# A change to a kernel

A Trainium2 kernel in Tile. Each change is traced through the code before it is run; then its result is given, and at the end why.

## The inputs

From the reference program:

~~~python
D_MODEL = 1024
BATCH = 1
SEQ = 1024
DEPTH = 1
DEC_BATCH = 1
DEC_SEQ = 512
PAST_LEN = 128
HEAD_DIM = 128
N_Q_HEADS = 8
N_KV_HEADS = 2
GROUP = N_Q_HEADS // N_KV_HEADS
Q_WIDTH = N_Q_HEADS * HEAD_DIM
KV_WIDTH = N_KV_HEADS * HEAD_DIM
WINDOW = 128
BLOCK = 128
ROT_DIM = HEAD_DIM // 4
ROPE_THETA = 500000.0
NEG_BIG = -1e30
LRU_WIDTH = 1280
LRU_BLOCKS = 10
LRU_BLOCK_DIM = LRU_WIDTH // LRU_BLOCKS
CONV_WIDTH = 4
CONV_PAD_LEFT = 2
LRU_C = 8.0
N_DIRS = 2
D_FF = ((8 * D_MODEL // 3 + 255) // 256) * 256
EPS = 1e-6
IN_WIDTH = Q_WIDTH + 2 * KV_WIDTH + 2 * LRU_WIDTH + 2 * D_MODEL
kernel_name = "hybrid_swa_rglru_parallel_encoder"
_drawn_inputs = setup_inputs
def setup_inputs(seed: int = 0) -> dict:
    key = jax.random.key(seed)
    ks = jax.random.split(key, 24)
    f32 = jnp.float32
    def nrm(k, shape, fan_in):
        return jax.random.normal(k, shape, f32) * (fan_in ** -0.5)
    def gain(k):
        return 1.0 + 0.05 * jax.random.normal(k, (DEPTH, D_MODEL), f32)
    a0 = jax.random.uniform(ks[12], (DEPTH, N_DIRS, LRU_WIDTH), f32, 0.9, 0.999)
    sig = a0 ** (1.0 / LRU_C)
    lam = jnp.log(sig) - jnp.log1p(-sig)
    return {
        "x_prompt": jax.random.normal(ks[0], (BATCH, SEQ, D_MODEL), f32),
        "x_sample": jax.random.normal(ks[1], (DEC_BATCH, DEC_SEQ, D_MODEL), f32),
        "norm_mix_pre": gain(ks[2]),
        "w_in": nrm(ks[3], (DEPTH, D_MODEL, IN_WIDTH), D_MODEL),
        "attn_sink": 0.5 * jax.random.normal(ks[4], (DEPTH, N_Q_HEADS), f32),
        "conv_w": nrm(ks[5], (DEPTH, CONV_WIDTH, LRU_WIDTH), CONV_WIDTH),
        "conv_b": 0.02 * jax.random.normal(ks[6], (DEPTH, LRU_WIDTH), f32),
        "lru_w_a": nrm(ks[7], (DEPTH, N_DIRS, LRU_BLOCKS, LRU_BLOCK_DIM, LRU_BLOCK_DIM), LRU_BLOCK_DIM),
        "lru_b_a": 0.02 * jax.random.normal(ks[8], (DEPTH, N_DIRS, LRU_WIDTH), f32),
        "lru_w_i": nrm(ks[9], (DEPTH, N_DIRS, LRU_BLOCKS, LRU_BLOCK_DIM, LRU_BLOCK_DIM), LRU_BLOCK_DIM),
        "lru_b_i": 0.02 * jax.random.normal(ks[10], (DEPTH, N_DIRS, LRU_WIDTH), f32),
        "lru_lambda": lam,
        "w_attn_proj": nrm(ks[13], (DEPTH, Q_WIDTH, D_MODEL), Q_WIDTH),
        "w_rec_proj": nrm(ks[14], (DEPTH, LRU_WIDTH, D_MODEL), LRU_WIDTH),
        "w_out": nrm(ks[15], (DEPTH, D_MODEL, D_MODEL), D_MODEL),
        "norm_mix_post": gain(ks[16]),
        "norm_ffn_pre": gain(ks[17]),
        "w_ffn_in": nrm(ks[18], (DEPTH, D_MODEL, 2 * D_FF), D_MODEL),
        "w_ffn_out": nrm(ks[19], (DEPTH, D_FF, D_MODEL), D_FF),
        "norm_ffn_post": gain(ks[20]),
    }
def setup_inputs(seed=0):
    import zlib
    import numpy as np
    out = dict(_drawn_inputs(seed))
    spreads = {}
    factors = {'attn_sink': 8.0, 'lru_b_a': 8.0, 'lru_b_i': 8.0}
    for name, (base, spread) in spreads.items():
        noise = np.random.default_rng([zlib.crc32(name.encode()), seed]).standard_normal(out[name].shape)
        drawn = base * np.exp(spread * noise) if base else spread * noise
        out[name] = __import__('jax').numpy.asarray(drawn.astype(out[name].dtype))
    for name, factor in factors.items():
        out[name] = (out[name] * factor).astype(out[name].dtype)
    return out
~~~

## The kernel

This version passes the check below. Parts that the changes do not touch are left out, as marked.

~~~python
from contextlib import ExitStack
import numpy as np
import concourse.bass as bass
import concourse.tile as tile
from concourse import mybir
from concourse._compat import with_exitstack
F32 = mybir.dt.float32
F32R = mybir.dt.float32r
I32 = mybir.dt.int32
AF = mybir.ActivationFunctionType
ALU = mybir.AluOpType
PSUM = bass.MemoryType.PSUM
DRAM = bass.MemoryType.DRAM
D = 1024
KD = 8
T = 1536
CH = 512
SEQS = ((0, 1024), (1024, 512))
NB = 12
HD = 128
NQ = 8
NKV = 2
GRP = 4
NL = 10
FF = 2816
KF = 22
EPS = 1e-6
SCALE = 1.0 / float(np.sqrt(128.0))
NEG = -1e30
BLK_SEQ = [(0, 8)] * 8 + [(8, 12)] * 4
O_CONVW, O_CONVB, O_BA, O_BI, O_LAM = 0, 40, 50, 70, 90
O_NPRE, O_NPOST, O_NFFN, O_NFPOST, O_SINK = 110, 118, 126, 134, 142
NPAR = 150
# ... lines 34 to 37 left out
    def __init__(self, t, bank=False):
        self.t, self.bank = t, bank
        self.w, self.r = (0.0, None), (0.0, None)
        self.stage, self.free, self.ok = None, True, False
        self.home, self.stale = None, False
    def last(self):
        return max(self.w[0], self.r[0])
class Op:
    def __init__(self, eng, n, fn, reads, writes):
        self.eng, self.n, self.fn, self.reads, self.writes = eng, n, fn, reads, writes
        self.two = len(reads) > 1 and not any(b.bank for b in reads)
class Ring:
    def __init__(self, bufs):
        self.bufs = list(bufs)
        for b in self.bufs:
            b.home = self
    def take(self):
        while not self.bufs:
            yield lambda: self.bufs
        self.bufs.sort(key=Buf.last)
        return self.bufs.pop(0)
    def put(self, b):
        assert b not in self.bufs
        self.bufs.append(b)
class Slot(Buf):
    def __init__(self, pool, tag, shape, types):
        self.pool, self.tag, self.shape, self.types, self.n = pool, tag, shape, types, 0
        super().__init__(self.tile(0))
        self.fo = False
    def tile(self, i):
        self.n += 1
        return self.pool.tile(self.shape, self.types[i], name=f"{self.tag}_{self.n}", tag=self.tag)
    def fresh(self):
        if self.stale:
            self.t, self.stale = self.tile(0), False
    def halves(self):
        yield lambda: self.free
        t, self.free, self.stale = self.tile(1), False, True
        self.parts = [Buf(t[:, j, :]) for j in range(2)]
        for b in self.parts:
            b.w, b.r, b.home = self.w, self.r, self
        return list(self.parts)
    def put(self, b):
        self.parts.remove(b)
        self.w, self.r = max(self.w, b.w, key=lambda x: x[0]), max(self.r, b.r, key=lambda x: x[0])
        self.free = not self.parts
def give(b):
    b.home.put(b)
def get(queue):
    while not queue:
        yield lambda: queue
    return queue.pop(0)
class Sched:
    RATE = {"E": (0.0, 2258.0), "V": (0.155, 960.0), "P": (0.23, 420.0), "A": (0.18, 1200.0)}
    def __init__(self, engines):
        self.engines, self.t = engines, dict.fromkeys(engines, 0.0)
        self.wire, self.programs, self.steps = 0.0, [], 0
    def spawn(self, gen, rank):
        self.programs.append([gen, rank, None])
    def head(self, p):
        while True:
# ... lines 99 to 104 left out
            try:
                p[2] = next(p[0])
            except StopIteration:
                self.programs.remove(p)
                return None
    def start(self, op, eng):
        def seen(x):
            return x[0] if x[1] == eng else x[0] + 0.1
        return max([self.t[eng]] + [seen(b.w) for b in op.reads]
                   + [max(seen(b.w), seen(b.r)) for b in op.writes])
    def end(self, op, eng, at):
        d = self.RATE[eng][0] + op.n / self.RATE[eng][1]
        if eng == "V" and op.two and "P" in self.t:
            d += min(max(self.t["P"] - at, 0.0), 2 * d) / 2
        return at + d
    def place(self, op):
        if op.eng != "VP":
            return self.start(op, op.eng), op.eng
        v, p = self.start(op, "V"), self.start(op, "P")
        return (p, "P") if self.end(op, "P", p) < self.end(op, "V", v) else (v, "V")
    def run(self):
        while self.programs:
# ... lines 127 to 139 left out
            if eng == "S":
                self.t["S"] = at + 0.4
                self.wire = max(self.wire, at + 1.3) + op.n * 512 / 300e3
                end = self.wire + 0.7
            else:
                end = self.t[eng] = self.end(op, eng, at)
            for b in op.reads:
# ... lines 147 to 151 left out
def layer(ctx, tc, xT, par, w_z, w_v, w_g, w_pa, w_prA, w_prB, w_o, w_fi, w_foA, w_foB, rope, cst, yT):
    nc = tc.nc
    pe, act, dve, pool, sp = nc.tensor, nc.scalar, nc.vector, nc.gpsimd, nc.sync
    ctx.enter_context(tc.manual_schedule())
    def f32(ap):
        return ap.bitcast(F32)
    dram = ctx.enter_context(tc.tile_pool(name="dram", bufs=1, space=DRAM))
    qsp = [dram.tile([128, T], F32, name=f"qsp{h}", tag=f"qsp{h}") for h in range(NQ)]
    ksp = [dram.tile([128, T], F32, name=f"ksp{h}", tag=f"ksp{h}") for h in range(NKV)]
    vsp = dram.tile([128, NB, 256], F32, name="vsp", tag="vsp")
    rsp = [dram.tile([128, T], F32, name=f"rsp{h}", tag=f"rsp{h}") for h in range(NL)]
    gsp = [dram.tile([128, T], F32, name=f"gsp{h}", tag=f"gsp{h}") for h in range(16)]
    asp = [[dram.tile([128, GRP, CH], F32, name=f"asp{h}_{c}", tag=f"asp{h}_{c}") for c in range(3)]
           for h in range(NKV)]
    const = ctx.enter_context(tc.tile_pool(name="const", bufs=1))
    P_ = const.tile([128, NPAR], F32, name="par")
    ones = const.tile([128, 128], F32, name="ones")
    dve.memset(ones, 1.0)
    lru = const.tile([128, 4, 20], F32, name="lru")
    negc, halfc = lru[:, 0, :], lru[:, 1, :]
    eps_t = const.tile([128, 1], F32, name="eps_t")
    dve.memset(eps_t, EPS)
    def rstd_from(ps, out, t, evac=None):
        act.activation(out, ps, AF.Abs_reciprocal_sqrt, bias=eps_t, scale=1.0 / D)
        if evac:
            act.activation(evac[0], evac[1], AF.Copy, scale=evac[2])
        dve.scalar_tensor_tensor(out=t, in0=ps, scalar=D * EPS, in1=out, op0=ALU.add, op1=ALU.mult)
        dve.scalar_tensor_tensor(out=t, in0=t, scalar=-0.5 / D, in1=out, op0=ALU.mult, op1=ALU.mult)
        dve.scalar_tensor_tensor(out=out, in0=t, scalar=1.5, in1=out, op0=ALU.add, op1=ALU.mult)
    def softplus_const(pl):
        def t(nm):
            return pl.tile([128, 20], F32, name=nm, bufs=1)
        ay, kf, f, e, w, w2, p, r = (t(x) for x in ("ay", "kf", "fr", "ee", "ww", "w2", "pp", "rr"))
        ki = pl.tile([128, 20], I32, name="ki", bufs=1)
# ... lines 186 to 223 left out
    wp = ctx.enter_context(tc.tile_pool(name="wp", bufs=1))
    sides = {}
    def wpair(nm):
        t = wp.tile([128, 2, 1024], F32R, name=nm, tag="w", bufs=3)
        return t[:, 0, :], t[:, 1, :]
    def split(x, hi, lo, eng):
        act.activation(hi, x, AF.Copy)
        eng.tensor_tensor(out=lo, in0=x, in1=f32(hi), op=ALU.subtract)
    class Stream:
        def __init__(self, specs):
            self.specs, self.raws, self.hls = specs, {}, {}
            self.nl = self.ns = self.i = 0
        def load_to(self, j):
            while self.nl < min(j, len(self.specs)):
                src = self.specs[self.nl][0]
                n = src.shape[1]
                r = wp.tile([128, 1024], F32, name=f"wr{self.nl}", tag="wraw", bufs=3)
                sp.dma_start(r[:, :n], src)
                self.raws[self.nl] = r[:, :n]
                self.nl += 1
        def split_to(self, j):
            while self.ns < min(j, len(self.specs)):
                self.load_to(self.ns + 1)
                _, alloc, eng = self.specs[self.ns]
                x = self.raws.pop(self.ns)
                n = x.shape[1]
                hi, lo = alloc(f"w{self.ns}")
                split(x, hi[:, :n], lo[:, :n], eng)
                self.hls[self.ns] = (hi, lo)
                self.ns += 1
        def next(self, ls=2):
            self.split_to(self.i + 1)
            w = self.hls.pop(self.i)
            self.i += 1
            self.ahead(ls)
            return w
        def ahead(self, ls=2):
            self.split_to(self.i + ls)
            self.load_to(self.ns + 3)
    def mm3(ps, ws, rhs, start=True, stop=True):
        for _ in mm3_steps(ps, ws, rhs, start, stop):
            pass
    def mm3_steps(ps, ws, rhs, start=True, stop=True):
        n = len(ws)
        for k, (wh, wl) in enumerate(ws):
            xh, xl = rhs[k]
            pe.matmul(ps, wh, xh, start=start and k == 0, stop=False)
            pe.matmul(ps, wh, xl, start=False, stop=False)
            pe.matmul(ps, wl, xh, start=False, stop=stop and k == n - 1)
            yield
    def wk(w, nk=8, m=128):
        return [(w[0][:, k * m:(k + 1) * m], w[1][:, k * m:(k + 1) * m]) for k in range(nk)]
    ZK, ZQ, ZRX, ZRG, ZGA = 0, 2, 10, 20, 30
    cpools = {}
    def bpair(nm):
        t = b0.tile([128, 2, 1024], F32R, name=nm, tag="bw", bufs=1)
        return t[:, 0, :], t[:, 1, :]
    specs = [(w_v[j], wpair, pool) for j in range(2)] + [(w_z[ZK], wpair, pool), (w_z[ZK + 1], bpair, pool)]
    specs += [(w_z[ZQ + j], wpair, pool) for j in range(NQ)]
    for n in range(NL):
        specs += [(w, wpair, pool) for w in [w_z[ZRX + n]] + [w_g[i] for i in range(n - 1, n) if n] + [w_z[ZRG + n]]]
    specs += [(w_z[ZGA], wpair, pool), (w_g[NL - 1], wpair, pool)]
    specs += [(w_z[ZGA + j], wpair, pool) for j in range(1, 16)]
    specs += [(w_prB[0][:, :1024], wpair, pool), (w_prB[0][:, 1024:], wpair, pool)]
    ws = Stream(specs)
    top = ctx.enter_context(tc.tile_pool(name="top", bufs=1, side="right"))
    top.tile([128, 104], F32, name="top")
    hp_cm = tc.tile_pool(name="hp", bufs=1, side="right")
    hp = hp_cm.__enter__()
    cs = hp.tile([128, 512], F32, name="cst")
    ident = cs[:, 0:128]
    mask = cs[:, 128:512]
    X1 = [hp.tile([128, 2, CH], F32, name=f"x1_{k}", tag=f"h{k}_2") for k in range(0, KD, 2)]
    H = [[hp.tile([128, 2, CH], F32R, name=f"h{k}_{c}", tag=f"h{k}_{c}") for k in range(KD)] for c in range(2)]
    def hs(c, lo=0, hi=CH):
        return [(H[c][k][:, 0, lo:hi], H[c][k][:, 1, lo:hi]) for k in range(KD)]
    b0_cm = tc.tile_pool(name="b0", bufs=2, reuse_waits="tile")
    b0 = b0_cm.__enter__()
    ps0_cm = tc.tile_pool(name="ps0", bufs=7, space=PSUM)
    ps0 = ps0_cm.__enter__()
    xs, xp = {}, {}
    def load_x(c, k0, k1, t0=0, t1=CH):
        for k in range(k0, k1, 2):
            if (c, k) not in xp:
                xp[c, k] = X1[k // 2] if c == 1 else b0.tile([128, 2, CH], F32, name=f"x{c}_{k}", tag="x", bufs=4)
                xs[c, k], xs[c, k + 1] = xp[c, k][:, 0, :], xp[c, k][:, 1, :]
            sp.dma_start(xp[c, k][:, :, t0:t1],
                         xT[k * 128:(k + 2) * 128, c * CH + t0:c * CH + t1].rearrange("(a p) t -> p a t", p=128))
    load_x(0, 0, KD, 0, 256)
    ws.load_to(2)
    sp.dma_start(P_, par)
    load_x(0, 0, KD, 256, CH)
    ws.load_to(4)
    load_x(1, 0, KD)
    rope_t = b0.tile([32, 2, 1024], F32, name="rope_t", bufs=1)
    sp.dma_start(rope_t, rope)
    sp.dma_start(cs, cst)
    def sq_tile(c, k):
        return b0.tile([128, CH], F32, name=f"sq{c}_{k}", tag="sq", bufs=3)
    def stats_steps(c, t0=0, t1=CH):
        acc = b0.tile([128, CH], F32, name=f"acc{c}_{t0}", tag="acc")[:, t0:t1]
        sq = None
        for k in range(KD + 1):
            if k > 1:
                dve.tensor_tensor(out=acc, in0=acc, in1=sq, op=ALU.add)
            if k < KD:
                sq = sq_tile(c, k)[:, t0:t1] if k else acc
                act.activation(sq, xs[c, k][:, t0:t1], AF.Square)
            yield acc
    def stats_in(c):
        *_, acc = stats_steps(c)
        return acc
    def st_tile(c):
        return ps0.tile([128, CH], F32, name=f"pst{c}", tag="st", bufs=1)
    def rstd_of(c, ps, n):
        rstd = b0.tile([128, CH], F32, name=f"rstd{c}", tag="rstd")[:, :n]
        rstd_from(ps[:, :n], rstd, b0.tile([128, CH], F32, name=f"nt{c}", tag="nt", bufs=1)[:, :n])
        return rstd
    def rstd_in(c, acc, n=CH):
        ps = st_tile(c)
        pe.matmul(ps[:, :n], ones, acc, start=True, stop=True)
        return rstd_of(c, ps, n)
    def norm_steps(c, rstd, t0=0, t1=CH, engs=(pool, dve, pool)):
        for k in range(KD + 1):
            if k < KD:
                hf = b0.tile([128, CH], F32, name=f"hf{c}_{k}", tag="hf", bufs=3)[:, :t1 - t0]
                dve.scalar_tensor_tensor(out=hf, in0=xs[c, k][:, t0:t1], scalar=P_[:, O_NPRE + k:O_NPRE + k + 1],
                                         in1=rstd, op0=ALU.mult, op1=ALU.mult)
            if k > 0:
                hi, lo = H[c][k - 1][:, 0, t0:t1], H[c][k - 1][:, 1, t0:t1]
                split(prev, hi, lo, engs[k % len(engs)])
            prev = hf
            yield
    def norm_in(*a, **kw):
        for _ in norm_steps(*a, **kw):
            pass
    def rope_copy(ps, n=CH):
        st = b0.tile([128, CH], F32, name="qst", tag="qst", bufs=6)[:, :n]
        act.activation(st, ps[:, :n], AF.Copy)
        return st
    def rope_store(st, dst, t0, n=CH):
        sw = b0.tile([32, CH], F32, name="qsw", tag="qsw", bufs=1)[:, :n]
        p0 = t0 % 1024
        dve.stream_shuffle(sw, st[0:32, :], mask=list(range(16, 32)) + list(range(16)))
        dve.tensor_tensor(out=sw, in0=sw, in1=rope_t[:, 1, p0:p0 + n], op=ALU.mult)
        dve.tensor_tensor(out=st[0:32, :], in0=st[0:32, :], in1=rope_t[:, 0, p0:p0 + n], op=ALU.mult)
        dve.tensor_tensor(out=st[0:32, :], in0=st[0:32, :], in1=sw, op=ALU.add)
        pool.dma_start(dst[:, t0:t0 + n], st)
    def v_blocks(*bs):
        xr = []
# ... lines 374 to 376 left out
        ps = [ps0.tile([128, 256], F32, name=f"psv{b}", tag="z") for b in bs]
# ... lines 378 to 380 left out
        for p, b in zip(ps, bs):
            st = b0.tile([128, 256], F32, name="vst", tag="vst", bufs=3)
            act.activation(st, p, AF.Copy)
            act.dma_start(vsp[:, b, :], st)
    def k_evac(ps, t0, n):
        st = [rope_copy(ps[j], n) for j in range(2)]
        yield
        for j in range(2):
            rope_store(st[j], ksp[j], t0, n)
        yield
    def k_parts(t0, n):
        ps = [ps0.tile([128, CH], F32, name=f"psk{j}_{t0}", tag="z") for j in range(2)]
        c, o = t0 // CH, t0 % CH
        yield from zip(*(mm3_steps(ps[j][:, :n], wk(wkq[j]), hs(c, o, o + n)) for j in range(2)), strict=True)
        yield k_evac(ps, t0, n)
    *_, acc = stats_steps(0, 0, 256)
    rstd = rstd_in("0a", acc, 256)
    wvt = [ws.next(0) for _ in range(2)]
    wkq = []
    for k, (_, acc) in enumerate(zip(norm_steps(0, rstd, 0, 256, (dve, dve)), stats_steps(0, 256, CH), strict=True)):
        if k in (2, 4):
            wkq.append(ws.next(0))
    st1 = stats_steps(1)
    for _ in range(4):
        next(st1)
    v_blocks(0, 1)
    for k, evac in enumerate(k_parts(0, 256)):
# ... lines 408 to 415 left out
    for k, evac in enumerate(k_parts(256, 256)):
        if k == 2:
            rstd = rstd_in(1, acc)
            for i, _ in enumerate(norm_steps(1, rstd)):
                if i % 2 and i > 2:
                    next(st2)
    evac1 = evac
    for _, evac in zip(range(KD + 1), k_parts(CH, CH), strict=True):
        pass
    *_, acc = st2
    next(evac0)
    next(evac1)
    H.append([hp.tile([128, 2, CH], F32R, name=f"h{k}_2", tag=f"h{k}_2") for k in range(KD)])
    v_blocks(4, 5)
    rstd = rstd_in(2, acc)
    next(evac)
    norm_in(2, rstd)
    next(evac0)
    next(evac1)
    list(evac)
    v_blocks(6, 7)
    v_blocks(8, 9, 10, 11)
    ws.ahead(2)
    for evac in k_parts(2 * CH, CH):
        pass
    list(evac)
    softplus_const(b0)
    for dst in qsp:
        w = ws.next()
        for c in range(3):
            ps = ps0.tile([128, CH], F32, name=f"psq{c}", tag="z")
# ... lines 447 to 450 left out
    la_cm = tc.tile_pool(name="la", bufs=1, reuse_waits="tile")
    la = la_cm.__enter__()
    psA_cm = tc.tile_pool(name="psA", bufs=8, space=PSUM, reuse_waits="tile")
    psA = psA_cm.__enter__()
    rx = la.tile([128, 2048], F32, name="rx")
    pool.memset(rx[:, 0:2], 0.0)
    pool.memset(rx[:, 1026:1028], 0.0)
    pool.memset(rx[:, 1540:1541], 0.0)
    RXC = (2, 514, 1028)
    RXS = ((0, 0, 1024), (1026, 1024, 512))
    def products(nm, n, w):
        for c in range(3):
            ps = psA.tile([128, CH], F32, name=f"{nm}{n}_{c}", tag="z")
            mm3(ps, wk(w), hs(c))
            yield c, ps
    def conv(n):
        xc = la.tile([128, T], F32, name=f"xc{n}", tag="xc")
        xh = la.tile([128, T], F32R, name=f"xh{n}", tag="xh")
        xl = la.tile([128, T], F32R, name=f"xl{n}", tag="xl")
# ... lines 470 to 481 left out
    def chain_gates(n, w, xc, xh, xl):
        R, I = {}, {}
        for d in range(2):
            for j, (nm, dic, off) in enumerate((("r", R, O_BA), ("i", I, O_BI)), 2 * d):
                dic[d] = la.tile([128, T], F32, name=f"{nm}{n}_{d}", tag=f"{nm}{d}")
                for c in range(3):
                    ps = psA.tile([128, CH], F32, name=f"pg{n}_{j}_{c}", tag="z")
                    mm3(ps, [(w[0][:, j * 128:(j + 1) * 128], w[1][:, j * 128:(j + 1) * 128])],
                        [(xh[:, c * CH:(c + 1) * CH], xl[:, c * CH:(c + 1) * CH])])
                    act.activation(dic[d][:, c * CH:(c + 1) * CH], ps, AF.Sigmoid,
                                   bias=P_[:, off + d * NL + n:off + d * NL + n + 1])
            dve.tensor_tensor(out=I[d], in0=I[d], in1=xc, op=ALU.mult)
        return R, I
    def chain_coeffs(n, R, I):
        S = {}
        for d in range(2):
            S[d] = la.tile([128, T], F32, name=f"s{n}_{d}", tag=f"s{d}")
            act.activation(S[d], R[d], AF.Tanh, scale=halfc[:, d * NL + n:d * NL + n + 1])
        for d in range(2):
            act.activation(R[d], R[d], AF.Exp, scale=negc[:, d * NL + n:d * NL + n + 1])
        for d in range(2):
            act.activation(S[d], S[d], AF.Sqrt)
        return S
    def chain_scan(n, R, I, S):
        for d in range(2):
            dve.tensor_tensor(out=I[d], in0=I[d], in1=S[d], op=ALU.mult)
            dve.scalar_tensor_tensor(out=I[d], in0=R[d], scalar=1.0, in1=I[d], op0=ALU.add, op1=ALU.mult)
        for d in range(2):
            for s0, sl in SEQS:
                o, a, u = (x[:, s0:s0 + sl] for x in (S[d], R[d], I[d]))
                if d == 1:
                    o, a, u = o[:, ::-1], a[:, ::-1], u[:, ::-1]
                dve.tensor_tensor_scan(out=o, data0=a, data1=u, initial=0.0, op0=ALU.mult, op1=ALU.add)
    def chain_out(n, S, gel, eng=pool):
        eng.tensor_tensor(out=S[0], in0=S[0], in1=S[1], op=ALU.add)
        eng.tensor_tensor(out=gel, in0=S[0], in1=gel, op=ALU.mult)
        pool.dma_start(rsp[n], gel)
    xs_n, gels = None, {}
    for n in range(NL):
        for c, ps in list(products("prx", n, ws.next())):
            act.activation(rx[:, RXC[c]:RXC[c] + CH], ps, AF.Copy)
        if n:
            R, I = chain_gates(n - 1, ws.next(), *xs_n)
            S = chain_coeffs(n - 1, R, I)
        prg = list(products("prg", n, ws.next()))
        xs_n = conv(n)
        gels[n] = la.tile([128, T], F32, name=f"gel{n}", tag="gel", bufs=3)
        for c, ps in prg:
            act.activation(gels[n][:, c * CH:(c + 1) * CH], ps, AF.Gelu_apprx_tanh)
        if n:
            chain_scan(n - 1, R, I, S)
            chain_out(n - 1, S, gels.pop(n - 1))
    def gates():
        for j in range(16):
            w = ws.next()
            for c in range(3):
                ps = cpools["zps"](f"pgt{j}_{c}")
                for _ in mm3_steps(ps, wk(w), hs(c)):
                    yield
                st = cpools["zst"](f"gst{j}_{c}")
                act.activation(st, ps, AF.Copy)
                pool.dma_start(gsp[j][:, c * CH:(c + 1) * CH], st)
    ga = gates()
    cpools["zps"] = lambda nm: psA.tile([128, CH], F32, name=nm, tag="z")
    cpools["zst"] = lambda nm: la.tile([128, CH], F32, name=nm, tag="gel", bufs=3)
    ZA = 50
    for i in range(24):
        next(ga)
    R, I = chain_gates(NL - 1, ws.next(), *xs_n)
    S = chain_coeffs(NL - 1, R, I)
    for i in range(24, 48):
        next(ga)
    chain_scan(NL - 1, R, I, S)
    for i in range(48, ZA):
        next(ga)
    chain_out(NL - 1, S, gels.pop(NL - 1), dve)
    psA_cm.__exit__(None, None, None)
    la_cm.__exit__(None, None, None)
    b1_cm = tc.tile_pool(name="b1", bufs=2, reuse_waits="tile")
    b1 = b1_cm.__enter__()
    ps1_cm = tc.tile_pool(name="ps1", bufs=1, space=PSUM, reuse_waits="tile")
    ps1 = ps1_cm.__enter__()
    psz_cm = tc.tile_pool(name="psz", bufs=3, space=PSUM, reuse_waits="tile")
    psz = psz_cm.__enter__()
    CHB = [(0, 5), (3, 8), (8, 12)]
    GROUPS = [(kv, c) for c in range(3) for kv in range(2)]
    LD_AT = ((1, "s", 1), (1, "p", 1), (2, "t", 1), (2, "s", 2), (3, "p", 0), (3, "p", 2), (0, "t", 1))
    def att_load(kv, c):
        b_lo, b_hi = CHB[c]
        nb = b_hi - b_lo
        def load(nm, src):
            r = b1.tile([128, 640], F32, name=f"{nm}{kv}{c}", tag="braw", bufs=2)
            n = src.shape[1] * (src.shape[2] if len(src.shape) > 2 else 1)
            sp.dma_start(r[:, :n] if len(src.shape) == 2 else r[:, :n].rearrange("p (b d) -> p b d", d=128), src)
            return r[:, :n]
        def qsrc(g):
            return qsp[kv * GRP + g][:, c * CH:(c + 1) * CH]
        def q_split(g):
            qh = b1.tile([128, 2, CH], F32R, name=f"qh{kv}{c}{g}", tag="qh", bufs=6)
            split(qr[g], qh[:, 0, :], qh[:, 1, :], dve)
            qs.append(qh)
        qr, qs = [], []
        vr = load("vr", vsp[:, b_lo:b_hi, kv * 128:(kv + 1) * 128])
        qr.append(load("qr0", qsrc(0)))
        yield
        vh = b1.tile([128, 2, 640], F32R, name=f"vh{kv}{c}", tag="vh", bufs=2)
        split(vr, vh[:, 0, :nb * 128], vh[:, 1, :nb * 128], dve)
        qr.append(load("qr1", qsrc(1)))
        yield
        q_split(0)
        kr = load("kr", ksp[kv][:, b_lo * 128:b_hi * 128])
        yield
        q_split(1)
        qr.append(load("qr2", qsrc(2)))
        yield
        kh = b1.tile([128, 2, 640], F32R, name=f"kh{kv}{c}", tag="kh", bufs=1)
        split(kr, kh[:, 0, :nb * 128], kh[:, 1, :nb * 128], dve)
        qr.append(load("qr3", qsrc(3)))
        yield
        q_split(2)
# ... lines 602 to 604 left out
    def att_scores(kv, c, b, d, out):
# ... lines 606 to 609 left out
        sm = b1.tile([128, 4, 8], F32, name=f"sm{kv}{b}", tag="sm", bufs=4)[:, :, :GRP]
        Ps = []
        for g in range(GRP):
            ps = ps1.tile([128, 384], F32, name=f"pss{kv}{b}{g}", tag="s", bufs=2)
# ... lines 614 to 618 left out
            p = b1.tile([128, 384], F32, name=f"p{kv}{b}{g}", tag="p", bufs=5)
# ... lines 620 to 634 left out
    def att_trans(kv, c, b, w0, w1, Ps, d, out):
        pts = []
        for j in range(w1 - w0):
            pt = ps1.tile([128, 512], F32, name=f"pt{kv}{b}{j}", tag="t", bufs=2)
            for g in range(GRP):
                pe.transpose(pt[:, g * 128:(g + 1) * 128], Ps[g][:, j * 128:(j + 1) * 128], ident)
            p2 = b1.tile([128, 2, 512], F32R, name=f"p2{kv}{b}{j}", tag="p2", bufs=3)
            act.activation(p2[:, 0, :], pt, AF.Copy)
            dve.tensor_tensor(out=p2[:, 1, :], in0=pt, in1=f32(p2[:, 0, :]), op=ALU.subtract)
            pts.append(p2)
            yield
        out.append((kv, c, b, w0, w1, pts, d))
    def att_pv(kv, c, b, w0, w1, pts, d):
        ps = ps1.tile([128, 512], F32, name=f"po{kv}{b}", tag="o", bufs=1)
        vh = d["v"]
        o = w0 - d["b_lo"]
        for _ in mm3_steps(ps, [(vh[:, 0, o + j, :], vh[:, 1, o + j, :]) for j in range(w1 - w0)],
                           [(p[:, 0, :], p[:, 1, :]) for p in pts]):
            yield
        st = b1.tile([128, GRP, 128], F32, name=f"ast{kv}{b}", tag="ast", bufs=2)
        act.activation(st, ps.rearrange("p (g q) -> p g q", q=128), AF.Copy)
        pool.dma_start(asp[kv][c][:, :, (b - 4 * c) * 128:(b - 4 * c + 1) * 128], st)
    def attention():
        d = None
        ld = att_load(*GROUPS[0])
        for _ in range(7):
            d = next(ld)
            yield
        s1 = None
        for i, (kv, c) in enumerate(GROUPS):
            for b in range(4 * c, 4 * c + 4):
                def steps(gen, kind, b=b - 4 * c):
                    nonlocal ld, d
                    for x, _ in enumerate(gen):
                        if (b, kind, x) == (1, "s", 1) and i + 1 < len(GROUPS):
                            ld = att_load(*GROUPS[i + 1])
                        if (b, kind, x) in LD_AT and ld:
                            d = next(ld) or d
                        yield
                o1, o2 = [], []
# ... lines 675 to 682 left out
                if o2:
                    yield from steps(att_pv(*o2[0]), "p")
                else:
                    yield from range(2)
        o2 = []
        yield from att_trans(*s1, o2)
        yield from att_pv(*o2[0])
    at = attention()
    A_STEPS = 7 + 6 * 16 + 68 + 68 + 3
    Z0, Z_STEPS = 90, 13 * 24
    A_FIRST = (51, 62, 66, 71, 76, 81, 86)
    cpools["zps"] = lambda nm: psz.tile([128, CH], F32, name=nm, tag="z")
    cpools["zst"] = lambda nm: b1.tile([128, CH], F32, name=nm, tag="gst", bufs=2)
    ia = 0
    for i in range(ZA, Z0):
        next(ga)
        if i in A_FIRST:
            next(at)
            ia += 1
    for i in range(Z_STEPS - Z0):
        next(ga)
        while (ia - 7) * (Z_STEPS - Z0) < (i + 1) * (A_STEPS - 7) and ia < A_STEPS:
            next(at, None)
            ia += 1
    for _ in at:
        pass
    b1_cm.__exit__(None, None, None)
    pre_cm = tc.tile_pool(name="pre", bufs=1, reuse_waits="tile")
    pre = ctx.enter_context(pre_cm)
    SLOT = ([128, 2, CH], (F32R, F32))
    B = [Slot(pre, f"bo{i}", *SLOT) for i in range(8)]
    A = {i: Slot(pre, f"ao{i}", *SLOT) for i in range(18, 28)}
    pre2_cm = tc.tile_pool(name="pre2", bufs=1, reuse_waits="tile")
    pre2 = pre2_cm.__enter__()
    def ar_src(c, k):
        return asp[k // GRP][c][:, k % GRP, :] if k < NQ else rsp[k - NQ][:, c * CH:(c + 1) * CH]
    raws, n_split = [], 0
    cpools["zst"] = lambda nm: pre2.tile([128, CH], F32, name=nm, tag="gst", bufs=2)
    def ar_load():
        k = (len(raws) + 8) % 18
        r = pre2.tile([128, CH], F32, name=f"arr{k}", tag="arr", bufs=4)
        sp.dma_start(r, ar_src(2, k))
        raws.append((k, r))
    for i in range(3 * 24):
        next(ga, None)
        if i % 4 == 0:
            while len(raws) < min(18, i // 4 + 3):
                ar_load()
        if i % 4 == 3:
            k, r = raws[n_split]
            u = (B[k] if k < 8 else A[10 + k]).t
            split(r, u[:, 0, :], u[:, 1, :], dve)
            n_split += 1
# ... lines 736 to 741 left out
    cp = ctx.enter_context(tc.tile_pool(name="cp", bufs=1, side="right", reuse_waits="tile"))
    psC = ctx.enter_context(tc.tile_pool(name="psC", bufs=1, space=PSUM, reuse_waits="tile"))
    for i in range(18):
        A[i] = Slot(cp, f"ao{i}", *SLOT)
    S = Sched({"E": pe, "V": dve, "P": pool, "A": act, "S": sp})
    for b in [A[i] for i in range(18, 28)] + B:
        b.stage, b.free = "pre", False
    def f32ring(nm, n):
        return Ring([Buf(cp.tile([128, CH], F32, name=f"{nm}{i}")) for i in range(n)])
    CO, HB, LD, TA, TB, NM, TW = (f32ring(nm, n) for nm, n in
                              (("co", 4), ("hb", 2), ("ld", 2), ("ta", 4), ("tb", 2), ("nm", 3), ("tw", 2)))
    PS = Ring([Buf(psC.tile([128, CH], F32, name=f"bk{i}"), True) for i in range(8)])
    def dtiles(nm, n, cs_=range(3)):
        return {(m, c): Buf(dram.tile([128, CH], F32, name=f"{nm}{m}_{c}", tag=f"{nm}{m}_{c}"))
                for m in range(n) for c in cs_}
# ... lines 757 to 759 left out
    def load(dst, src, ap=None, n=CH):
        if isinstance(src, Buf):
            yield lambda: src.ok
            return (yield Op("S", n, lambda e: e.dma_start(dst.t[:, :n], src.t), [src], [dst]))
        yield Op("S", n, lambda e: e.dma_start(dst.t[:, :n], src), [], [dst])
    def store(dst, src, ap=None):
        if isinstance(dst, Buf):
            yield Op("S", CH, lambda e: e.dma_start(dst.t, src.t), [src], [dst])
            dst.ok = True
        else:
            yield Op("S", CH, lambda e: e.dma_start(dst, src.t), [src], [])
    def actv(out, in_, func, R, W, n=CH, **kw):
        yield Op("A", n, lambda e: e.activation(out, in_, func, **kw), R, W)
    def tt(out, a, b, op, R, W, eng="V", n=CH):
        yield Op(eng, n, lambda e: e.tensor_tensor(out=out, in0=a, in1=b, op=op), R, W)
    def hi(x, xap, s, n=CH):
        yield from actv(s.t[:, 0, :n], xap, AF.Copy, [x], [s], n)
    def lo(x, xap, s, n=CH, eng="VP"):
        yield from tt(s.t[:, 1, :n], xap, f32(s.t[:, 0, :n]), ALU.subtract, [x, s], [s], eng, n)
    SEQ = [("Bpr", m) for m in range(KD)] + [("Bpa", m) for m in range(KD)]
# ... lines 780 to 785 left out
    QUADS = {"Apa": w_pa, "Awo": w_o}
    def raw_of(kind, i):
        if kind in ("Bpa", "Bwo"):
            return [(w_pa if kind == "Bpa" else w_o)[i]]
        if kind in QUADS:
            return [QUADS[kind][2 * i], QUADS[kind][2 * i + 1]]
# ... lines 792 to 802 left out
    RAW, SR = None, None
    rawq, SQ = [], []
    def wload():
        for kind, i in SEQ[1:]:
            for src in raw_of(kind, i):
                r = yield from RAW.take()
                n = src.shape[1]
                yield Op("S", n, lambda e, r=r, n=n, src=src: e.dma_start(r.t[:, :n], src), [], [r])
                rawq.append((r, n))
    def wsplit(x, xap, n):
        s = yield from SR.take()
        yield from hi(x, xap, s, n)
        yield from lo(x, xap, s, n)
        SQ.append(s)
    def wprep():
        for kind, i in SEQ[1:]:
# ... lines 819 to 826 left out
            if kind == "Apr":
                r2, n, o2 = r1, n1 // 4, n1 // 2
            else:
                r2, n2 = yield from get(rawq)
                n, o2 = n1 // 2, 0
# ... lines 832 to 857 left out
    PROD = 7
    def slot(i, p):
        return A[4 * i + p]
    def t_stage(stage, npair, source, prep=None):
        queue = []
        S.spawn(t_loads(queue, npair, source), 3)
        for p in range(npair):
            yield from t_pair(stage, p, queue, prep)
    def t_loads(queue, npair, source):
        for p in range(npair):
            yield lambda: slot(0, p).free
            for j, n in ((0, 0), (0, 1), (1, 1), (1, 0)):
                x = yield from TA.take()
                yield from source(x, 2 * p + j, n)
                queue.append(x)
    def t_pair(stage, p, queue, prep):
        sl = [slot(i, p) for i in range(PROD)]
        def operand(j, n):
            x = yield from get(queue)
            if prep:
                yield from prep(x, 2 * p + j, n)
            return x
        def sub(o, x, y):
            yield from tt(o.t, x.t, y.t, ALU.subtract, [x, y], [o], "VP")
        def h(x, i):
            yield lambda: sl[i].free
            sl[i].fresh()
            yield from hi(x, x.t, sl[i])
        def l(x, i):
            yield from lo(x, x.t, sl[i])
            sl[i].stage, sl[i].free = stage, False
# ... lines 889 to 914 left out
    def plainly(ring, stage, todo, source, prep=None):
        ahead = []
        def loads():
            for t, k, n in todo:
                yield lambda: t.free
                x = yield from ring.take()
                yield from source(x, k, n)
                ahead.append(x)
        S.spawn(loads(), 3)
        for t, k, n in todo:
            x = yield from get(ahead)
            yield from plain_operand(stage, t, x, k, n, prep)
    def plain_operand(stage, t, x, k, n, prep=None):
        if prep:
            yield from prep(x, k, n)
        yield lambda: t.free
        t.fresh()
        yield from hi(x, x.t, t)
        yield from lo(x, x.t, t)
        t.stage, t.free = stage, False
        give(x)
    def from_ar(k0, c0):
        def src(x, k, n):
            yield from load(x, ar_src(c0 + n, k0 + k))
        return src
    def from_tiles(ts, c0, k0=0):
        def src(x, k, n):
            yield from load(x, ts[k0 + k, c0 + n])
        return src
    def from_norm(r):
        def prep(x, k, n):
            yield Op("V", CH, lambda e: e.scalar_tensor_tensor(
                out=x.t, in0=x.t, scalar=P_[:, O_NFFN + k:O_NFFN + k + 1], in1=r[n].t, op0=ALU.mult, op1=ALU.mult),
                [x, r[n]], [x])
        return prep
    acc, n_acc = {}, {}
    def square_add(key, srcbuf, srcap):
        a = acc[key]
        first = key not in n_acc
        n_acc.setdefault(key, 0)
        if first:
            yield from actv(a.t, srcap, AF.Square, [srcbuf], [a])
        else:
            sq = yield from HB.take()
            yield from actv(sq.t, srcap, AF.Square, [srcbuf], [sq])
            yield from tt(a.t, a.t, sq.t, ALU.add, [a, sq], [a], "VP")
            HB.put(sq)
        n_acc[key] += 1
    def rstd(a):
        done = []
        S.spawn(rstd_steps(a, done), -1)
        yield lambda: done
# ... lines 967 to 970 left out
        yield from actv(a.t, ps.t, AF.Abs_reciprocal_sqrt, [ps], [a], bias=eps_t, scale=1.0 / D)
        def stt(o, i0, sc, i1, o0, R, W):
            yield Op("V", CH, lambda e: e.scalar_tensor_tensor(out=o.t, in0=i0.t, scalar=sc, in1=i1.t, op0=o0,
                                                               op1=ALU.mult), R, W)
# ... lines 975 to 980 left out
    def from_list(bufs, source, queue):
        for x, *args in bufs:
            if isinstance(x, Ring):
                x = yield from x.take()
            elif isinstance(x, tuple):
                slot_, j = x
                if j == 0:
                    slot_.two_ = yield from slot_.halves()
                x = slot_.two_[j]
            yield from source(x, *args)
            queue.append((x, *args))
    def first_norm(todo, xroom, aroom, c0, sums, queue):
        xq, aq = [], []
        def x_in(x, k, n):
            c = c0 + n
            yield from load(x, xT[k * 128:(k + 1) * 128, c * CH:(c + 1) * CH])
# ... lines 997 to 1004 left out
        for _ in todo:
# ... lines 1006 to 1011 left out
            if n not in seen:
                seen.add(n)
                yield from actv(s.t, b.t, AF.Square, [b], [s])
            else:
                yield from actv(a.t, b.t, AF.Square, [b], [a])
                yield from tt(s.t, s.t, a.t, ALU.add, [a, s], [s], "VP")
# ... lines 1018 to 1023 left out
    def proj(gate, first, m, c, src, bank):
# ... lines 1025 to 1027 left out
        yield from tt(g.t, g.t, src.t, ALU.mult, [g, src], [g])
        (PS if bank else CO).put(src)
        if first:
            yield from store(psp[m, c], g)
        else:
            p = yield from HB.take()
            yield from load(p, psp[m, c])
# ... lines 1035 to 1038 left out
    def scaled(key, off, out, m, c, src, bank):
        yield from square_add((key, c), src, src.t)
        w = P_[:, off + m:off + m + 1]
        if bank:
# ... lines 1043 to 1046 left out
            HB.put(o)
        else:
            yield from actv(src.t, src.t, AF.Copy, [src], [src], scale=w)
            yield from store(out[m, c], src)
            CO.put(src)
    def mix_out(m, c, src, bank):
        yield from scaled("mix", O_NPOST, mixsp, m, c, src, bank)
    def f_out(p, m, c, src):
# ... lines 1055 to 1058 left out
        if p == 2:
            old = fin[m, c] = yield from roomy(2 * m + c)
        else:
            old = yield from LD.take()
        yield from load(old, fop[p - 1][m, c])
        yield from tt(old.t, old.t, src.t, ALU.add, [old, src], [old], "VP")
        CO.put(src)
        if p == 2:
            yield from square_add(("f", c), old, old.t)
            yield from actv(old.t, old.t, AF.Copy, [old], [old], scale=P_[:, O_NFPOST + m:O_NFPOST + m + 1])
        else:
            yield from store(fop[p][m, c], old)
            LD.put(old)
    def b_fi(j, pg, pu):
        s = yield from HB.take()
        yield from actv(s.t, pg.t, AF.Silu, [pg], [s])
        PS.put(pg)
        yield from tt(s.t, s.t, pu.t, ALU.mult, [s, pu], [s])
        PS.put(pu)
        yield from store(fsp[j, 2], s)
        HB.put(s)
    class Job:
        def __init__(self, extra, before):
            self.extra, self.before, self.taken, self.done, self.banks = extra, before, False, set(), {}
        def did(self, x):
            return lambda: x in self.done
    def quad_out(J, block, fi=None):
        def add(o, x, i):
            yield J.did(i)
            bank = J.banks[i]
            yield from tt(o.t, x.t, bank.t, ALU.add, [x, bank], [o])
# ... lines 1090 to 1124 left out
    def mm(bank, w, x, first, last):
        (wh, wl), (xh, xl) = w, x
        pe.matmul(bank, wh, xh, start=first, stop=False)
        pe.matmul(bank, wh, xl, start=False, stop=False)
        pe.matmul(bank, wl, xh, start=False, stop=last)
    def hl(b, a=0, n=CH):
        return b.t[:, 0, a:a + n], b.t[:, 1, a:a + n]
    def mm_op(bank, s, col, x, first, last):
        yield Op("E", 3 * CH, lambda e: mm(bank.t, hl(s, col, 128), hl(x), first, last), [s, x], [bank])
    jobs = []
    def quad(stage, npair, block, final, extra=0, fi=None):
        J = Job(extra, jobs[-1] if jobs else None)
# ... lines 1137 to 1173 left out
    def extra_slot(k, n):
        i = 2 * k + n
        return A[4 * (i // 2) + 2 + i % 2]
    def plain(stage, xs, out, final, ready=None):
        bank = yield from PS.take()
        s = None
        for i, x in enumerate(xs):
# ... lines 1181 to 1183 left out
            if ready is None:
                yield from mm_op(bank, s, 128 * (i % 4), x, i == 0, i == len(xs) - 1)
                if i % 4 == 3 or i == len(xs) - 1:
                    SR.put(s)
            else:
                w = ready[i]
                yield Op("E", 3 * CH, lambda e: mm(bank.t, w, hl(x), i == 0, i == len(xs) - 1), [x], [bank])
# ... lines 1191 to 1195 left out
    EO = [0, 2, 4, 6, 1, 3, 5, 7]
    def pe_main():
        ready = wk(ws.next(0)) + wk(ws.next(0), 2)
        for kind, i in SEQ:
            m = i
            if kind == "Bpr":
                yield from plain("pre", [A[i] for i in range(18, 28)], lambda bk: proj(1, True, m, 2, bk, True), m == 7,
                                 ready if m == 0 else None)
                if m == 0:
                    start_rest()
# ... lines 1206 to 1227 left out
            elif kind == "Afi":
                yield from quad("fi", 4, None, m == KF - 1, 0, m)
            else:
                p = int(kind[-1])
                if p == 2 and m == 0:
                    for c in range(2):
                        acc["f", c] = yield from NM.take()
                yield from quad(kind[1:], 3 if p == 2 else 4, lambda r, n, s, b, m=m, p=p: f_out(p, 2 * m + r, n, s), m == 3)
    ROOM = [4 * i + 3 for i in range(PROD)] + [0, 1, 2, 4, 5, 6, 8, 9, 10, 12, 13, 14, 16, 17, 18, 20, 21]
    tail, fin = {}, {}
    def roomy(i):
        if i // 2 not in tail:
            u = A[ROOM[i // 2]]
            yield lambda: u.fo
            tail[i // 2] = yield from u.halves()
        return tail[i // 2][i % 2]
    def b_fo(half):
# ... lines 1245 to 1257 left out
        for i in range(4):
            m = 4 * half + i
            S.spawn(scaled("f", O_NFPOST, fof, m, 2, banks[i], True) if half == 0 else b_tail(m, banks[i]), 1)
    def b_tail(m, bank):
        o = fin[m, 2] = yield from roomy(40 + m)
        yield from square_add(("f", 2), bank, bank.t)
        yield from actv(o.t, bank.t, AF.Copy, [bank], [o], scale=P_[:, O_NFPOST + m:O_NFPOST + m + 1])
        PS.put(bank)
    def build_a():
# ... lines 1267 to 1280 left out
        for part in range(3):
            yield from t_stage(f"fo{part}", 4 if part < 2 else 3, from_tiles(fsp, 0, 8 * part))
        xs = {}
        for m in range(KD):
# ... lines 1285 to 1294 left out
    def last_out(m, c, o, x, r):
        yield from tt(o.t, o.t, r.t, ALU.mult, [o, r], [o], "VP")
        yield from tt(x.t, x.t, o.t, ALU.add, [o, x], [x], "VP")
        yield from store(yT[m * 128:(m + 1) * 128, c * CH:(c + 1) * CH], x)
# ... lines 1299 to 1303 left out
        yield from first_norm([(k, 0) for k in range(8)], xroom, aroom, 2, sums, queue)
# ... lines 1305 to 1325 left out
    def start_rest():
        nonlocal RAW, SR
        room = [wp.tile([128, 2, 1024], F32R, name=f"sw{i}", tag="w", bufs=3).rearrange("p a b -> p (a b)")
                for i in range(3)]
        SR = Ring([Buf(t[:, a:a + 1024].rearrange("p (a b) -> p a b", a=2)) for t in room for a in (0, 1024)])
        RAW = Ring([Buf(wp.tile([128, 1024], F32, name=f"rw{i}", tag="wraw", bufs=3)) for i in range(3)])
        S.spawn(wload(), 2)
        S.spawn(wprep(), 2)
        S.spawn(build_a(), 3)
        S.spawn(build_b(), 3)
    S.spawn(pe_main(), 0)
    S.run()
def _wtiles(w, mt=128):
    k, m = w.shape
    return np.ascontiguousarray(
        w.reshape(k // 128, 128, m // mt, mt).transpose(2, 1, 0, 3)).reshape(m // mt, 128, (k // 128) * mt)
def _ktiles(w):
    k, m = w.shape
    return w.reshape(k // 128, 128, m // 128, 128).transpose(2, 0, 1, 3)
def _cat(ts):
    return np.ascontiguousarray(np.concatenate(ts, axis=-1))
def _eo(w):
    t = _ktiles(w)
    return _cat([t[:, k] for j in range(2) for k in range(j, 8, 2)])
def _cols(v):
    return np.ascontiguousarray(v.reshape(-1, 128).T)
def kernel(**inputs):
# ... lines 1353 to 1359 left out
    order = list(range(8, 10)) + list(range(0, 8)) + list(range(12, 48))
    w_z = np.ascontiguousarray(wt[order])
    w_v = np.ascontiguousarray(
        w_in[:, 1280:1536].reshape(2, 4, 128, 256).transpose(0, 2, 1, 3)).reshape(2, 128, 1024)
    ga = np.stack([a["lru_w_a"][0], a["lru_w_i"][0]], axis=1)
    w_g = np.ascontiguousarray(ga.transpose(2, 3, 0, 1, 4)).reshape(10, 128, 512)
    w_pr = _ktiles(a["w_rec_proj"][0])
    quads = w_pr.reshape(4, 2, 10, 128, 128)
# ... lines 1368 to 1393 left out
    arrays = {
        "xT": xT, "par": par, "w_z": w_z, "w_v": w_v, "w_g": w_g,
        "w_pa": _eo(a["w_attn_proj"][0]), "w_prA": w_prA, "w_prB": w_prB,
        "w_o": _eo(a["w_out"][0]), "w_fi": _eo(a["w_ffn_in"][0]), "w_foA": w_foA, "w_foB": w_foB,
# ... lines 1398 to 1400 left out
    args = [nc.dram_tensor(n, v.shape, mybir.dt.from_np(v.dtype), kind="ExternalInput").ap() for n, v in arrays.items()]
    args.append(nc.dram_tensor("yT", (D, T), F32, kind="ExternalOutput").ap())
# ... lines 1403 to 1408 left out
~~~

## The check

Each version is built for the chip and then run in the instruction-level simulator with its race detector on. The run must end, and the outputs must be finite and agree with the reference within bounds. A version can fail by a data race, a semaphore race, a deadlock, NaN or inf, wrong values, a read of memory that it has not written, or a refusal by the build. The simulator fills memory that was never written with NaN and refuses most reads of bytes that still belong to an earlier tile. Tile gives a tile its slot at its first write; tiles of one tag take their slots in the order in which the code first writes them, while other ready work may be reordered; a deadlock over slots is found when the kernel is built.

## Change 1, to the kernel above

~~~diff
--- before.py
+++ after.py
@@ -282,8 +282,8 @@
     specs += [(w_z[ZQ + j], wpair, pool) for j in range(NQ)]
     for n in range(NL):
         specs += [(w, wpair, pool) for w in [w_z[ZRX + n]] + [w_g[i] for i in range(n - 1, n) if n] + [w_z[ZRG + n]]]
-    specs += [(w_z[ZGA], wpair, pool), (w_g[NL - 1], wpair, pool)]
-    specs += [(w_z[ZGA + j], wpair, pool) for j in range(1, 16)]
+    specs += [(w_z[ZGA], wpair, pool), (w_z[ZGA + 1], wpair, pool), (w_g[NL - 1], wpair, pool)]
+    specs += [(w_z[ZGA + j], wpair, pool) for j in range(2, 16)]
     specs += [(w_prB[0][:, :1024], wpair, pool), (w_prB[0][:, 1024:], wpair, pool)]
     ws = Stream(specs)
     top = ctx.enter_context(tc.tile_pool(name="top", bufs=1, side="right"))
@@ -545,11 +545,11 @@
     cpools["zps"] = lambda nm: psA.tile([128, CH], F32, name=nm, tag="z")
     cpools["zst"] = lambda nm: la.tile([128, CH], F32, name=nm, tag="gel", bufs=3)
     ZA = 50
-    for i in range(24):
+    for i in range(36):
         next(ga)
     R, I = chain_gates(NL - 1, ws.next(), *xs_n)
     S = chain_coeffs(NL - 1, R, I)
-    for i in range(24, 48):
+    for i in range(36, 48):
         next(ga)
     chain_scan(NL - 1, R, I, S)
     for i in range(48, ZA):
~~~

### Trace

1. Hunks, in order.
 - Hunk 1 changes the order of `specs`. The tail was ZGA, `w_g[9]`, ZGA+1, ZGA+2, ...; it becomes ZGA, ZGA+1, `w_g[9]`, ZGA+2, .... Touched: tags "w" (bufs=3) and "wraw" (bufs=3).
 - Hunk 2 runs 36 steps of `ga` before the last `chain_gates`, instead of 24. Touched: the `ws` index, psA tag "z" (8 banks) and la tag "gel".
 - Hunk 3 (same place) starts the next loop at 36. The steps still total 48.

2. Does each consumer receive its own weight? `gates` calls `w = ws.next()` once per j, then yields 8 times for each of 3 chunks, so 24 per j. Calls 0..23 consume ZGA. Call 24 evacuates j=0, c=2 and then takes the next entry, now ZGA+1. Calls 24..35 make 12 steps of j=1: c=0 whole, c=1 half. `chain_gates(NL - 1, ws.next(), *xs_n)` then takes the third entry, `w_g[9]`, 512 columns wide. Call 48 takes ZGA+2. The pairing is right, so no wrong value comes from the order.

3. Which "w" tiles are live? `next` ends in `self.ahead(ls)`, that is `self.split_to(self.i + ls)` with ls=2: the two following entries are split.
 - `next` for ZGA: w_z[ZGA+1] and w_g[9] are split. Three tiles: ZGA, ZGA+1, w_g9.
 - `next` for ZGA+1 at call 24: ZGA+2 is split. All 24 steps of ZGA already stand in the code, so its slot can be released. Three tiles: ZGA+1, w_g9, ZGA+2.
 - `next` for w_g9 after call 35: `split_to` reaches ZGA+3, a fourth tile.

4. Can ZGA+3 have a slot at that point? ZGA+1 still has 12 steps to be read, calls 36..47, after `chain_gates`. w_g9 is read by the `chain_gates` that follows. ZGA+2 is first read at call 48. None of the three has had its last read when ZGA+3's first write is met. In the earlier code the corresponding request was for ZGA+2, with ZGA, w_g9 and ZGA+1 present; ZGA's reads were all earlier in the code, so it was released.

5. What does the waiting write hold up? The first write is in `split`: `act.activation(hi, x, AF.Copy)`, on ScalarE, and it precedes the Sigmoids of `chain_gates` in the code. The kernel enters `tc.manual_schedule()`, read here as keeping each engine's instructions in code order. The Trainium skill gives ScalarE's queue as strict FIFO, so a waiting instruction there holds back those behind it.

6. Might w_g9 be released without ScalarE? `chain_gates` has 2 directions × 2 gates × 3 chunks = 12 `pg` tiles, all reading w_g9. psA has 8 banks, and `pgt1_1` holds one half accumulated. At most 7 are free, so the eighth `pg` tile needs a Sigmoid evacuation. That Sigmoid stands behind the split copy of ZGA+3. The cycle is: split copy of ZGA+3 → release of a "w" slot → last matmul of `chain_gates` → bank → Sigmoid → split copy.

7. Might another slot come first? ZGA+1's remaining matmuls follow all the `chain_gates` matmuls on TensorE, and ZGA+2's follow those. Both lie behind the same block. A choice of any of the three slots gives the cycle, whether slots go by rotation or from a free list.

8. Could reordering save it? If the Sigmoids were moved before the split copy, w_g9 would be released and the build would go on. The printed code is arranged as though order is kept: `ws.next(0)` holds back the split while `wvt` and `wkq` are held, and `ws.ahead(2)` stands after `v_blocks(8, 9, 10, 11)`. That supports step 5, but does not prove it.

9. Remaining places. `pgt1_1` holding one psA bank across `chain_gates` leaves 7, enough on its own when Sigmoids run. Tag "gel" has 3 buffers: `gels[9]` keeps one and the `gst` tiles share two, as they did over calls 24..47 before. The accumulation group of `pgt1_1` stays alone in its own bank, so other groups' starts do not clear it. xh and xl of `conv(9)` have no later writer. From call 48 on the stream index equals the earlier one.

10. Weighing. The data pairing, banks and shapes hold. The fault is four "w" tiles needed at once with three slots, the fourth's first write on ScalarE ahead of the evacuations that would release one. It closes on every slot choice if engine order is kept; only reordering would avoid it. Forecast: a deadlock over slots, found at the build.

Verdict before the run: it deadlocks (chance of passing: 9 in 100).

### Result

The version deadlocked.

~~~text
DeadlockException: Deadlock detected!
Tile w45_4749 (needed by I-4750, InstActivation from kernel.py::230) is waiting for a slot of tag 'w' of pool 'wp' (bufs=3); all of that tag's slots are held by w42_4504, w43_4614, w44_4703.
Tile wr48_4752 (needed by I-4753, InstDMACopy from kernel.py::241) is waiting for a slot of tag 'wraw' of pool 'wp' (bufs=3); all of that tag's slots are held by wr45_4507, wr46_4617, wr47_4706.
Tile pg9_2_1_4793 (needed by I-4794, InstMatmult from kernel.py::270) is waiting for a slot of tag 'z' of pool 'psA' (bufs=8); all of that tag's slots are held by pg9_0_0_4755, pg9_0_1_4760, pg9_0_2_4765, pg9_1_0_4771, pg9_1_1_4776, pg9_1_2_4781, pg9_2_0_4788, pgt1_1_4736.
If the tiles on a line above must be live at the same time, raise bufs= for their tag or give some of them another tag.
  line 1403, in kernel: with tile.TileContext(nc) as tc:
~~~

## Trying a fix

Steps 3 to 6 found it. Tile w45_4749 is ZGA+3, blocked by w42 (ZGA+1), w43 (`w_g[NL - 1]`) and w44 (ZGA+2); `pg9_2_1` is the eighth gate tile, seven `pg9` tiles and `pgt1_1` filling psA. The repair must postpone that split past `chain_gates` and call 47.

~~~diff
--- before.py
+++ after.py
@@ -548,5 +548,5 @@
     for i in range(36):
         next(ga)
-    R, I = chain_gates(NL - 1, ws.next(), *xs_n)
+    R, I = chain_gates(NL - 1, ws.next(1), *xs_n)
     S = chain_coeffs(NL - 1, R, I)
     for i in range(36, 48):
~~~

With `ls=1`, `split_to` asks only for entries through w44, already split, and `load_to(48)` adds nothing. At call 48 `ws.next()` splits w45 and w46; w42 and w43 have had all their reads earlier in the code, so two slots come free beside w44. From there the stream state equals the passing version's. Seven banks remain for the gates. The remaining risk is an unseen dependency around the half-open `pgt1_1`, which looks small. Chance of passing: 93 in 100.

The patched version passed the check.

The run confirms that postponing one split cures the fault for the check; the patched version was not run on a chip. "must postpone that split past `chain_gates` and call 47" asks too much: once `chain_gates` has read w43, its slot can serve w45, before call 47 too. The 36-step stretch stays; what is given up is splitting ZGA+3 ahead of `chain_gates`. All hunks ran together.

## Why change 1 failed

The rule, from the code and the message: a prefetched tile needs a slot that is released without waiting for work queued behind the prefetch's own first write, where each engine keeps its order. Here the three slots of `bufs=3` offered none.

In the passing kernel ZGA's 24 steps were all issued before the last `chain_gates`, so its slot could go to the newest split.

On a chip. The build stops while the instructions are being ordered, so no program exists and nothing reaches a chip.

The trace in hindsight. Steps 3 and 4 decided it, and step 6 closed the cycle; these hold. Steps 5 and 8 rested on a reading of `manual_schedule` as keeping each engine's order; the result settles that no reordering rescued this build. Step 7's claim that any slot choice fails agrees with the message, which finds all three held. The stalled raw load wr48 was not foretold, but it only follows from w45's wait. The patched version bears out step 9: the half-accumulated `pgt1_1` may keep its bank across `chain_gates`.

To carry over. When a weight's use is stretched across another consumer in a prefetching stream, count the tiles still to be read at each `next`, prefetches included, against `bufs`. Then check whether the engine that makes the prefetch's first write must also free what those reads wait for.
